# Two-layer modulated diffusion transformer with feed-forward, windowed and grouped-query attention

A Trainium2 kernel in Tile, and a series of changes to it. Each change is traced through the code, then its result is given.

The kernel keeps the transposed activations in `hT` and runs, per layer, a feed-forward block, an attention block and a second feed-forward block. `PE` does three-product matmuls on split weights that `emit_split` puts into the seven `w` slots, and `resid` adds the `proj_out` results into `hT` scaled by a gate. The modulation vectors come from `w_ada`: modules 0 and 1 at the start, others in 16 quanta each that `ada_step` runs between `ffn` matmul groups, or as streamed items inside `attention`. After a module's last quantum, `ada_total` (for `ada_step` modules alone) and `ada_columns` are queued by `later` and run when `tick` has advanced `clock` far enough, or at a `flush`; `derived` then fills `gsc` and `hgt`. Callbacks so placed fix the program order in which a module is written and read, and Tile orders accesses by that program order.

## The inputs

The reference program's inputs, by name, type and shape:

~~~text
x: float32 [1, 256, 1024]
c: float32 [1, 1024]
ctx: float32 [1, 256, 1024]
c_ctx: float32 [1024]
w_ada: float32 [2, 1024, 9216]
b_ada: float32 [2, 9216]
norm_g: float32 [2, 3, 1024]
ffn1_up: float32 [2, 1024, 5632]
ffn1_down: float32 [2, 2816, 1024]
ffn2_up: float32 [2, 1024, 5632]
ffn2_down: float32 [2, 2816, 1024]
w_in: float32 [2, 1024, 1792]
w_out: float32 [2, 1024, 1024]
na_rpb: float32 [2, 4, 15, 31]
pool_w: float32 [2, 4, 64, 64]
pool_scale: float32 [2, 256]
q_norm_g: float32 [2, 64]
k_norm_g: float32 [2, 64]
final_g: float32 [1024]
~~~

## The kernel

This version passes the check below. Parts that the changes do not touch are left out, as marked.

~~~python
from contextlib import ExitStack
import numpy as np
import concourse.bass as bass
import concourse.tile as tile
from concourse import mybir
from concourse._compat import with_exitstack
F32 = mybir.dt.float32
F32R = mybir.dt.float32r
I32 = mybir.dt.int32
AF = mybir.ActivationFunctionType
ALU = mybir.AluOpType
AX = mybir.AxisListType
D = 1024
KD = 8
TX = 256
NT = 512
DFF = 2816
NEG = -1.0e30
EPS = 1e-6
RSQRT_MAGIC = 1597463007.0 - 4194304.0
FPARTS = [(0, 8), (8, 6), (14, 8)]
RAW_BUFS = 3
NA_LOOK = 5
GQA_LOOK = 3
LOOKS = (((0, 6),), ((0, 6),))
ADAQ = lambda nc: nc.sync
ADA_AHEAD = 2
ADA_RATE = 1.3
ADA_TOT = 22.0
T2K = 12
W_BUFS = 7
@with_exitstack
def dit_kernel(
    ctx: ExitStack,
    tc: tile.TileContext,
    x, c, ctx_in, c_ctx, w_ada, b_ada, norm_g,
    ffn1_up, ffn1_down, ffn2_up, ffn2_down, w_in, w_out,
    na_rpb, pool_w, pool_scale, q_norm_g, k_norm_g, final_g,
    k_ident, k_rot, k_rope, k_mask, k_pool, k_edge,
    out,
):
    nc = tc.nc
    PSUM = bass.MemoryType.PSUM
    const = ctx.enter_context(tc.tile_pool(name="const", bufs=1))
    rawp = ctx.enter_context(tc.tile_pool(name="rawp", bufs=RAW_BUFS))
    wp = ctx.enter_context(tc.tile_pool(name="wp", bufs=W_BUFS))
    actp = ctx.enter_context(tc.tile_pool(name="actp", bufs=2))
    tmp = ctx.enter_context(tc.tile_pool(name="tmp", bufs=3))
    small = ctx.enter_context(tc.tile_pool(name="small", bufs=3))
    dramp = ctx.enter_context(tc.tile_pool(name="dramp", bufs=1, space=bass.MemoryType.DRAM))
    ps_mm = ctx.enter_context(tc.tile_pool(name="ps_mm", bufs=5, space=PSUM))
    ps_aux = ctx.enter_context(tc.tile_pool(name="ps_aux", bufs=2, space=PSUM))
    ps_ada = ctx.enter_context(tc.tile_pool(name="ps_ada", bufs=1, space=PSUM))
    PE, ACT, DVE, POOL, SP = nc.tensor, nc.scalar, nc.vector, nc.gpsimd, nc.sync
    hT = const.tile([128, KD, NT], F32, name="hT")
    ident = const.tile([128, 128], F32, name="ident")
    rot = const.tile([128, 128], F32, name="rot")
    rope = const.tile([128, 2, TX], F32, name="rope")
    mask = const.tile([128, 64], mybir.dt.uint32, name="mask")
    ones = const.tile([128, 1], F32, name="ones")
    hind = const.tile([128, 2], F32, name="hind")
    colsA = const.tile([128, 112], F32, name="colsA")
    colsB = const.tile([128, 112], F32, name="colsB")
    sc = const.tile([128, KD, 32], F32, name="sc")
    modT = const.tile([128, 144, 2], F32, name="modT")
    gsc = const.tile([128, 6, KD, 2], F32, name="gsc")
    hgt = const.tile([128, 4, KD, 2], F32, name="hgt")
    bm = const.tile([128, 2048], F32, name="bm")
    edge = const.tile([128, 2, 4, 8], F32, name="edge")
    pwbd = const.tile([128, 2, 128], F32, name="pwbd")
    def mm_bank(dt=F32):
        return ps_mm.tile([128, 512], dt, tag="mm", name="mm")
    def aux_bank():
        return ps_aux.tile([128, 512], F32, tag="aux", name="aux")
    pending = []
    clock = [0.0]
    def later(us, fn):
        pending.append([clock[0] + us, fn])
    def tick(us):
        clock[0] += us
        while True:
            ready = [p for p in pending if p[0] <= clock[0]]
            if not ready:
                return
            p = min(ready, key=lambda q: q[0])
            pending.remove(p)
            p[1]()
    def flush():
        while pending:
            p = min(pending, key=lambda q: q[0])
            pending.remove(p)
            p[1]()
# ... lines 93 to 95 left out
    def add_main(src3, shape, splits):
        stream.append(("main", src3, shape, splits))
    def add_ada(g, k):
        stream.append(("ada", g, k))
    extra = []
    borrowed = set()
    def emit_load():
        item = stream[st["load"]]
        if item[0] == "main" and extra:
            borrowed.add(st["load"])
            raw = extra.pop(0)
        else:
            st["raws"] += 1
            raw = rawp.tile([128, 2048], F32, tag="raw", name="raw")
        if item[0] == "main":
            _, src, shape, _ = item
            n = shape[0] * shape[1]
            dst = raw[:, 0:n].rearrange("p (a b) -> p a b", a=shape[0])
            if isinstance(src, list):
                w = shape[1] // len(src)
                for i, s in enumerate(src):
                    SP.dma_start(out=dst[:, :, i * w:(i + 1) * w], in_=s)
            else:
                SP.dma_start(out=dst, in_=src)
        else:
            _, g, k = item
            m0, m1 = 2 * g, 2 * g + 1
            if m0 // 9 == m1 // 9:
                SP.dma_start(out=raw, in_=w_ada[m0 // 9, k * 128:(k + 1) * 128, (m0 % 9) * D:(m0 % 9) * D + 2 * D])
            else:
                for i, m in enumerate((m0, m1)):
                    SP.dma_start(out=raw[:, i * D:(i + 1) * D], in_=w_ada[m // 9, k * 128:(k + 1) * 128, (m % 9) * D:(m % 9) * D + D])
        slots[("raw", st["load"])] = raw
        st["load"] += 1
    raw_wants = []
    def loads():
        while raw_wants and st["raws"] < RAW_BUFS:
            st["raws"] += 1
            raw_wants.pop(0)()
        while st["load"] < len(stream) and (st["raws"] < RAW_BUFS or stream[st["load"]][0] == "main" and extra):
            emit_load()
    ada_ps = {}
    def ada_quantum(g, k, raw):
        if k == 0:
            ada_ps[g] = ps_ada.tile([128, 512], F32, tag="ada", name="ada")
        ps = ada_ps[g]
        for j in range(4):
            PE.matmul(out=ps[32 * j:32 * j + 32, :], lhsT=sc[:, k, :], rhs=raw[:, j * 512:(j + 1) * 512], start=(k == 0), stop=(k == KD - 1))
        st["raws"] -= 1
        loads()
        if k == KD - 1:
            sb = ada_rows(ada_ps.pop(g))
            later(5.0, lambda: ada_columns(sb, [2 * g, 2 * g + 1], 2))
    ada_load, ada_todo = [], []
    def ada_step():
        st["due"] = st.get("due", 0) + (2 if not ada_todo or ada_todo[0][0] == 2 else ADA_RATE)
        while st["due"] >= 1:
            st["due"] -= 1
            ada_one()
    def ada_one():
        while ada_load and len(ada_todo) < ADA_AHEAD + 1:
            m, h, k = ada_load.pop(0)
            raw = tmp.tile([128, 512], F32, tag="t2k", bufs=T2K, name="ada_raw")
            ADAQ(nc).dma_start(out=raw, in_=w_ada[m // 9, k * 128:(k + 1) * 128, m % 9 * D + h * 512:m % 9 * D + (h + 1) * 512])
            ada_todo.append((m, h, k, raw))
        if not ada_todo or len(ada_todo) <= ADA_AHEAD and ada_load:
            return
        m, h, k, raw = ada_todo.pop(0)
        if h + k == 0:
            st["out"] += 1
            ada_ps["acc"] = wp.tile([128, 2, D], F32, tag="w", name="ada_acc")
        acc = ada_ps["acc"]
        for s in range(2):
            o, col = acc[:, s, h * 512:(h + 1) * 512], sc[:, k, s:s + 1]
            if k == 0:
                ACT.activation(out=o, in_=raw, func=AF.Copy, scale=col)
            else:
                DVE.scalar_tensor_tensor(out=o, in0=raw, scalar=col, in1=o, op0=ALU.mult, op1=ALU.add)
        if h == 1 and k == KD - 1:
            later(5.0 if m == 2 else ADA_TOT, lambda: ada_total(m, acc))
    def ada_total(m, acc):
        ps = ps_ada.tile([128, 512], F32, tag="ada", name="ada")
        for j in range(4):
            PE.matmul(out=ps[32 * j:32 * j + 32, :].rearrange("p (s f) -> p s f", s=2), lhsT=ones.to_broadcast([128, 32]),
                      rhs=acc[:, :, j * 256:(j + 1) * 256], start=True, stop=True)
        st["out"] -= 1
        tick(0.86)
        sb = ada_rows(ps)
        later(5.0, lambda: ada_columns(sb, [m], 1))
        pump()
    def ada_rows(ps):
        sb = tmp.tile([128, 512], F32, tag="t2k", bufs=T2K, name="adasb")
        ACT.copy(out=sb, in_=ps)
        return sb
    def ada_columns(sb, ms, n):
        tp = aux_bank()
        sel = ident.rearrange("p (j w) -> p j w", j=4)[:, :, 0:n]
        for q in range(4):
            PE.matmul(out=tp[:, q * 4 * n:(q + 1) * 4 * n].rearrange("p (j s) -> p j s", j=4), lhsT=sb[:, q * 128:(q + 1) * 128], rhs=sel, start=True, stop=True)
        for i, m in enumerate(ms):
            l, mod = divmod(m, 9)
            sl = modT[:, l * 72 + mod * 8:l * 72 + mod * 8 + 8, :]
            if n == 1:
                v, o = tp[:, 0:16].rearrange("p (s q j) -> p j q s", s=2, q=2), sl.rearrange("p (j q) s -> p j q s", j=4)
            else:
                v, o = tp[:, 0:32].rearrange("p (q j s) -> p j q s", q=4, j=4)[:, 2 * i:2 * i + 2], sl.rearrange("p (j q) s -> p j q s", j=2)
            bsrc = (colsB if l else colsA)[:, mod * 8:mod * 8 + 8].rearrange("p (j q) -> p j q", j=o.shape[1])
            DVE.tensor_tensor(out=o, in0=v, in1=bsrc[:, :, :, None].to_broadcast(list(o.shape)), op=ALU.add)
            derived(l, mod)
    def derived(l, mod):
        sl = modT[:, l * 72 + mod * 8:l * 72 + mod * 8 + 8, :]
        i = mod // 3
        if mod % 3 == 1:
            o = 72 + i * 8
            DVE.scalar_tensor_tensor(
                out=gsc[:, l * 3 + i], in0=sl, scalar=1.0,
                in1=(colsB if l else colsA)[:, o:o + 8, None].to_broadcast([128, 8, 2]), op0=ALU.add, op1=ALU.mult)
        elif mod in (2, 8):
            DVE.tensor_scalar(out=hgt[:, l * 2 + (mod == 8)], in0=sl, scalar1=0.5, scalar2=None, op0=ALU.mult)
    def next_main(force=False):
        while (force or not st.get("hold")) and st["split"] < len(stream) and stream[st["split"]][0] == "ada" and ("raw", st["split"]) in slots:
            _, g, k = stream[st["split"]]
            raw = slots.pop(("raw", st["split"]))
            st["split"] += 1
            later(0.0, lambda g=g, k=k, raw=raw: ada_quantum(g, k, raw))
        return ("raw", st["split"]) in slots and stream[st["split"]][0] == "main"
    def run_ada():
        i = st["split"]
        if i < len(stream) and stream[i][0] == "ada" and st.get("sub", 0) == 0 and ("raw", i) in slots:
            _, g, k = stream[i]
            st["split"] += 1
            ada_quantum(g, k, slots.pop(("raw", i)))
            tick(0.93)
            return True
        return False
    def emit_split(between=None):
        if not next_main(True):
            tick(0.0)
            assert next_main(True)
        i, j = st["split"], st.get("sub", 0)
        _, src, shape, splits = stream[i]
        raw = slots[("raw", i)]
        a, b = shape
        v = raw[:, 0:a * b].rearrange("p (a b) -> p a b", a=a)
        sl = splits[j](v)
        n0, n1 = sl.shape[1], sl.shape[2]
        w = wp.tile([128, 2, 1024], F32R, tag="w", name="w")
# ... lines 243 to 252 left out
        if j == len(splits):
            slots.pop(("raw", i))
            if i not in borrowed:
                st["raws"] -= 1
            i, j = i + 1, 0
# ... lines 258 to 262 left out
    def pump():
        while st["out"] < st["look"] and next_main():
            emit_split()
    def take():
        while st["nslot"] <= st["take"]:
            emit_split()
        s = slots.pop(("w", st["take"]))
        st["take"] += 1
        return s
    def done(n=1):
        st["out"] -= n
        pump()
    MM = {512: 0.2138, 256: 0.1079}
    def mm3(ps, pairs, n, start, stop):
        last = len(pairs) - 1
        for i, ((wh, wl), (ah, al)) in enumerate(pairs):
            PE.matmul(out=ps, lhsT=wh, rhs=ah, start=start and i == 0, stop=False)
            PE.matmul(out=ps, lhsT=wh, rhs=al, start=False, stop=False)
            PE.matmul(out=ps, lhsT=wl, rhs=ah, start=False, stop=stop and i == last)
            tick(3 * MM[n])
    def wcol(slot, k, j):
        return slot[0][:, k, j * 128:(j + 1) * 128], slot[1][:, k, j * 128:(j + 1) * 128]
    def acol(a, k, lo, hi):
        return a[:, 0, k, lo:hi], a[:, 1, k, lo:hi]
    accs = {}
    adds = []
    def acc_chunk(vs, k):
        lo, hi = vs[0] * TX, vs[-1] * TX + TX
        if k == 0:
            if 0 in vs:
                accs["sum"] = tmp.tile([128, NT], F32, tag="acc", bufs=1, name="acc")
# ... lines 294 to 297 left out
        sq = tmp.tile([128, NT], F32, tag="t2k", bufs=T2K, name="sq")[:, 0:hi - lo]
# ... lines 299 to 302 left out
        else:
            acc = accs["sum"]
            adds.append(lambda: DVE.tensor_tensor(out=acc[:, lo:hi], in0=acc[:, lo:hi], in1=sq, op=ALU.add))
            later(0.9, lambda: adds and adds.pop(0)())
    def rsqrt(ps, n, scale):
        vv = small.tile([128, 40], F32, tag="rs_v", name="rs_v")[:, 0:n]
        y = small.tile([128, 40], F32, tag="rs_y", name="rs_y")[:, 0:n]
        t = small.tile([128, 40], F32, tag="rs_t", name="rs_t")[:, 0:n]
        DVE.tensor_scalar(out=vv, in0=ps, scalar1=0.5 * scale, scalar2=0.5 * EPS, op0=ALU.mult, op1=ALU.add)
        DVE.tensor_scalar(out=y.bitcast(I32), in0=vv.bitcast(I32), scalar1=-0.5, scalar2=RSQRT_MAGIC, op0=ALU.mult, op1=ALU.add)
        for _ in range(3):
# ... lines 314 to 316 left out
            else:
                DVE.tensor_tensor(out=t, in0=y, in1=y, op=ALU.mult)
                DVE.tensor_tensor(out=t, in0=t, in1=vv, op=ALU.mult)
            DVE.scalar_tensor_tensor(out=y, in0=t, scalar=1.5, in1=y, op0=ALU.subtract, op1=ALU.mult, reverse0=True)
        return y
    rstds = {}
    def stat(v):
        while adds:
            adds.pop(0)()
        ps = aux_bank()
# ... lines 327 to 331 left out
    def spread(v):
        rb = aux_bank()
        for tb in range(2):
            PE.matmul(out=rb[:, tb * 128:(tb + 1) * 128], lhsT=rstds[v][:, tb:tb + 1].to_broadcast([128, 128]), rhs=ident, start=True, stop=True)
        return rb
    def apply(v, i, a, pace=0.0, rb=None):
        rb = rb or spread(v)
        cols = slice(v * TX, v * TX + TX)
        l, n = divmod(i, 3)
        ts = {}
        def low(k):
            ah, al = acol(a, k, v * TX, v * TX + TX)
            sh = modT[:, l * 72 + 3 * n * 8 + k, v:v + 1]
            if k not in ts:
                return
            DVE.scalar_tensor_tensor(out=al, in0=ts.pop(k), scalar=sh, in1=ah.bitcast(F32), op0=ALU.add, op1=ALU.subtract)
        def step(k):
            if k < KD:
                t = ts[k] = tmp.tile([128, TX], F32, tag="nt", bufs=3, name="nt")
                DVE.scalar_tensor_tensor(out=t, in0=hT[:, k, cols], scalar=gsc[:, i, k, v:v + 1], in1=rb[:, 0:TX], op0=ALU.mult, op1=ALU.mult)
                ACT.activation(out=acol(a, k, v * TX, v * TX + TX)[0], in_=t, func=AF.Identity, bias=modT[:, l * 72 + 3 * n * 8 + k, v:v + 1])
            if k:
                low(k - 1)
        nxt = [0]
        def upto(k):
            while nxt[0] <= min(k, KD):
                nxt[0] += 1
                step(nxt[0] - 1)
# ... lines 360 to 366 left out
    def act_tile(dt=F32R):
        t = actp.tile([128, 8192], dt, tag="act", name="act")
        return t.rearrange("p (s k t) -> p s k t", s=2, k=KD)
    def resid(ps, k, v, gate):
        cols = slice(v * TX, v * TX + TX)
        DVE.scalar_tensor_tensor(out=hT[:, k, cols], in0=ps, scalar=gate[:, k, v:v + 1], in1=hT[:, k, cols], op0=ALU.mult, op1=ALU.add)
    def halves(both):
        return (0, 1) if both else (0,)
    def proj_out(src, kl, ppair, gate, both, final, after):
        n = NT if both else TX
        nsl = KD // ppair
        for i in range(nsl - 2 if final else nsl):
            s = take()
            pss = [mm_bank() for _ in range(ppair)]
            for k in range(kl):
                for j in range(ppair):
                    mm3(pss[j][:, 0:n], [(wcol(s, k, j), src(k, 0, n))], n, k == 0, k == kl - 1)
            for j in range(ppair):
                for v in halves(both):
                    resid(pss[j][:, v * TX:v * TX + TX], ppair * i + j, v, gate)
                if final:
                    acc_chunk(halves(both), ppair * i + j)
            done()
            ada_step()
        if not final:
            return
        sl = [take() for _ in range(2)]
        for v in halves(both):
            for i in range(2):
                for j in range(ppair):
                    ch = ppair * (nsl - 2 + i) + j
                    ps = mm_bank()
                    mm3(ps[:, 0:TX], [(wcol(sl[i], k, j), src(k, v * TX, v * TX + TX)) for k in range(kl)], TX, True, True)
                    resid(ps[:, 0:TX], ch, v, gate)
                    acc_chunk((v,), ch)
            after(v)
        st["out"] -= 2
        later(6.0, pump)
    def boundary(i):
        a = {}
        did = {}
        def go(v):
            if ("go", v) not in did:
                st_(v)
                did["go", v] = True
                if "t" not in a:
                    a["t"] = act_tile()
                did[v] = apply(v, i, a["t"], 0.8)
        def st_(v):
            if ("st", v) not in did:
                did["st", v] = True
                stat(v)
        def after(v):
            later(1.4, lambda: st_(v))
            later(3.5, lambda: go(v))
        def need(v, k):
            go(v)
            did[v](k + 1)
        a["need"] = need
        return a, after
# ... lines 427 to 436 left out
    def up_evac(pa, pb, g, m, nm, lo, hi):
        shp = "p (m t) -> p m t"
        n = nm * (hi - lo)
        s = tmp.tile([128, 512], F32, tag="t2k", bufs=T2K, name="sil")
        u = tmp.tile([128, 512], F32, tag="t2k", bufs=T2K, name="gf")
        ACT.activation(out=s[:, 0:n], in_=pa[:, 0:n], func=AF.Silu)
        def rest():
            DVE.tensor_tensor(out=u[:, 0:n], in0=s[:, 0:n], in1=pb[:, 0:n], op=ALU.mult)
            uv = u[:, 0:n].rearrange(shp, m=nm)
            gh, gl = g[:, 0, m:m + nm, lo:hi], g[:, 1, m:m + nm, lo:hi]
            ACT.copy(out=gh, in_=uv)
            DVE.tensor_tensor(out=gl, in0=uv, in1=gh.bitcast(F32), op=ALU.subtract)
        return rest
    def ffn(a, gate, both, after, split_first, prep=None, mods=()):
        n = NT if both else TX
        ada_load.extend((m, h, k) for m in mods for h in range(2) for k in range(KD))
        for pi, (f0, nf) in enumerate(FPARTS):
            if pi == 1 and prep:
                prep()
            g = act_tile()
            m = 0
            if "products" in a and pi == 0:
                pss = a["products"]()
                for i in range(2):
                    up_evac(pss[2 * i], pss[2 * i + 1], g, i, 1, 0, n)()
                m = 2
            elif pi == 0 and split_first:
                sl = [take() for _ in range(4)]
                by_halves((sl[0::2], sl[1::2]), a, both, lambda v, pss: up_evac(pss[0], pss[1], g, 0, 2, v * TX, v * TX + TX)())
                m = 2
            while m < nf:
                pa, pb = mm_bank(), mm_bank()
                s = take()
                mm3(pa[:, 0:n], [(wcol(s, k, 0), acol(a["t"], k, 0, n)) for k in range(KD)], n, True, True)
                rest = up_evac(pa, pb, g, m, 1, 0, n)
                done()
                ada_step()
                s = take()
                mm3(pb[:, 0:n], [(wcol(s, k, 0), acol(a["t"], k, 0, n)) for k in range(KD)], n, True, True)
                rest()
                done()
                ada_step()
                m += 1
            proj_out(lambda k, lo, hi, g=g: acol(g, k, lo, hi), nf, 1, gate, both, pi == 2, after)
    def ffn_stream(up, down):
        c0 = lambda v: v[:, :, 0:128]
        c1 = lambda v: v[:, :, 128:256]
        for f0, nf in FPARTS:
            for fj in range(f0 * 128, (f0 + nf) * 128, 128):
                srcs = [up[:, o + fj:o + fj + 128].rearrange("(k p) f -> p k f", p=128) for o in (0, DFF)]
                add_main(srcs, (KD, 256), [c0, c1])
            for dp in range(4):
                add_main(down[f0 * 128:(f0 + nf) * 128, dp * 256:(dp + 1) * 256].rearrange("(k p) d -> p k d", p=128), (nf, 256), [c0, c1])
    def attn_stream(l, ada=()):
        ada = list(ada)
        w = w_in[l]
        c0 = lambda v: v[:, :, 0:128]
        c1 = lambda v: v[:, :, 128:256]
        k0 = lambda v: v[:, 0:4, :]
        k1 = lambda v: v[:, 4:8, :]
        def blk(lo):
            return w[:, lo:lo + 256].rearrange("(k p) f -> p k f", p=128)
        def fill():
            if ada:
                add_ada(*ada.pop(0))
        add_main(blk(256), (KD, 256), [c0, c1])
        add_main(blk(1536), (KD, 256), [c0, c1])
        add_main(blk(0), (KD, 256), [c0, c1])
        add_main(blk(512), (KD, 256), [k0, k1])
        add_main(blk(768), (KD, 256), [k0, k1])
        for j in range(2):
            srcs = [w[:, 1024 + t * 256 + j * 128:1024 + t * 256 + j * 128 + 128].rearrange("(k p) f -> p k f", p=128) for t in range(2)]
            cc = [lambda v, i=i: v.rearrange("p k (t c) -> p (k t) c", t=2)[:, :, i * 64:(i + 1) * 64] for i in range(2)]
            add_main(srcs, (KD, 256), cc)
        for part in range(2):
            for dq in range(2):
                for _ in range((0, 4, len(ada), 0)[2 * part + dq]):
                    fill()
                src = w_out[l][part * 512:(part + 1) * 512, dq * 512:(dq + 1) * 512].rearrange("(k p) d -> p k d", p=128)
                add_main(src, (4, 512), [lambda v: v[:, :, 0:256], lambda v: v[:, :, 256:512]])
    def attn_prep(l):
        if l == 0:
            ACT.dma_start(out=mask, in_=k_mask)
            ACT.dma_start(out=rot, in_=k_rot)
            ACT.dma_start(out=edge, in_=k_edge)
            ACT.dma_start(out=rope, in_=k_rope.rearrange("s p t -> p s t"))
        POOL.memset(bm, NEG)
        POOL.memset(pwbd, 0.0)
        for g in range(4):
            p0 = 64 * (g % 2)
            SP.dma_start(out=pwbd[p0:p0 + 64, g // 2, p0:p0 + 64], in_=pool_w[l, g])
        tab = dramp.tile([4, 64, 465], F32, tag="tab", name="tab")
        SP.dma_start(out=tab, in_=bass.AP(tensor=na_rpb.tensor, offset=l * 4 * 465, ap=[[465, 4], [0, 64], [1, 465]]))
        def go():
            braw = rawp.tile([128, 2048], F32, tag="raw", name="braw")
            bv = braw.rearrange("p (t h k) -> p t h k", t=2, h=4)
            for r in range(4):
                for h in range(4):
                    src = bass.AP(tensor=tab.tensor, offset=tab.offset + h * 64 * 465 + (7 - r) * 31 + 15, ap=[[464, 64], [31, 4], [1, 64]])
                    POOL.dma_start(out=bv[64 * (r % 2):64 * (r % 2) + 64, r // 2, h, :].rearrange("p (a b) -> p a b", a=4), in_=src)
            def ready():
                DVE.copy_predicated(
                    out=bm.rearrange("p (t k) -> p t k", k=64),
                    mask=mask[:, None, :].to_broadcast([128, 32, 64]),
                    data=braw.rearrange("p (t k) -> p t k", k=64))
                st["raws"] -= 1
                loads()
            later(15.0, ready)
        raw_wants.append(go)
    qng = lambda l: colsB[:, 108 + l:109 + l]
    kng = lambda l: colsB[:, 110 + l:111 + l]
    def attention(l, a, both):
# ... lines 549 to 551 left out
        B = actp.tile([128, 8192], F32, tag="act", name="qkv")
        o0 = [0]
        def carve(n, pat, **kw):
            r = B[:, o0[0]:o0[0] + n].rearrange(pat, **kw)
            o0[0] += n
            return r
# ... lines 558 to 563 left out
        A = a["t"]
        bmv = bm.rearrange("p (t h k) -> p t h k", t=2, h=4)
        O = [None]
        sl = [take() for _ in range(4)]
        def key_tile():
            st["out"] += 1
            return wp.tile([128, 4, 512], F32R, tag="w", name="K")
        K = {("na", hp): key_tile() for hp in range(2)}
        def split_keys(kt, src, lo, hi):
            for i in range(2):
                for p0 in (0, 64):
                    ACT.copy(out=kt[p0:p0 + 64, i, lo:hi], in_=src[64 * i:64 * i + 64])
            for i in range(2):
                r = slice(64 * i, 64 * i + 64)
                DVE.tensor_tensor(out=kt[r, 2, lo:hi], in0=src[r], in1=kt[r, i, lo:hi].bitcast(F32), op=ALU.subtract)
        def split_queries(dst, src, scale=None):
            for i in range(2):
                r, o = slice(64 * i, 64 * i + 64), slice(64 - 64 * i, 128 - 64 * i)
# ... lines 582 to 588 left out
        def rotate(q, n):
# ... lines 590 to 593 left out
            t = tmp.tile([128, 512], F32, tag="t2k", bufs=T2K, name="rot_t")
# ... lines 595 to 597 left out
            def add():
                DVE.tensor_tensor(out=q, in0=q, in1=tv, op=ALU.add)
            later(1.5, add)
        ksq = tmp.tile([128, 512], F32, tag="t2k", bufs=T2K, name="ksq")
# ... lines 602 to 628 left out
        Q = {}
        for j in range(2):
# ... lines 631 to 633 left out
            for v in halves(both):
                if v:
                    q = tmp.tile([128, 512], F32R, tag="t2k", bufs=T2K, name="qst")
# ... lines 637 to 654 left out
        pmd = [tmp.tile([128, 512], F32, tag="t2k", bufs=T2K, name="pmd") for _ in range(2)]
        for b in range(2):
            ACT.dma_start(out=pmd[b].rearrange("p (g t) -> p g t", g=4), in_=k_pool[b])
        rq8 = small.tile([128, 40], F32, tag="rq8", bufs=1, name="rq8")
        PT = {}
        def queries(br, kind, hs):
            v, c = int(br == "c"), hs[0]
            if (kind, v, c) not in Q:
                q = tmp.tile([128, 512], F32R, tag="t2k", bufs=T2K, name="qst").rearrange("p (i t) -> p i t", i=2)
                split_queries(q, qc[:, c, v * TX:v * TX + TX])
                Q[kind, v, c] = q
            return Q[kind, v, c]
        def scores(br, kind, hs, t):
# ... lines 668 to 672 left out
            S = [mm_bank() for _ in hs]
# ... lines 674 to 684 left out
        def soft(br, kind, h, t, S):
            n = 1 if br == "x" else 2
            w = 512 // n
            nm = small.tile([128, 8], F32, tag="nm", bufs=6, name="nm")
            P = tmp.tile([128, 512], F32, tag="t2k", bufs=T2K, name="P")
# ... lines 690 to 699 left out
            def norm():
                DVE.reciprocal(out=nm[:, 4:4 + n], in_=nm[:, 2:2 + n])
                for i in range(n):
                    DVE.tensor_scalar(out=P[:, i * w:(i + 1) * w], in0=P[:, i * w:(i + 1) * w], scalar1=nm[:, 4 + i:5 + i], scalar2=None, op0=ALU.mult)
            return P, norm
        def flip(br, kind, hs, t, Ps):
            nkb = 4 if br == "x" else 2
            for h, (P, _) in zip(hs, Ps):
                key = (br, kind, h // 2)
                if key not in PT:
                    PT[key] = [wp.tile([128, 2, nkb, TX], F32, tag="w", name="PT"), 0]
# ... lines 711 to 724 left out
                if PT[key][1] == nkb:
                    if O[0] is None:
                        ready.append(key)
                    else:
                        later(0.9, lambda key=key: pv(*key))
        ready = []
        missing = [0]
# ... lines 732 to 748 left out
        def run(jobs, fill):
            prev = None
            for n, job in enumerate(jobs + [None]):
                if prev:
                    for _, norm in prev[1]:
                        norm()
                cur = (job, scores(*job)) if job else None
                fill()
                if prev:
# ... lines 758 to 763 left out
        def rest_in():
            yield from token_major(u, nb)
            qst.append(mm_bank())
            for j in range(2):
                sl = [take(), take()]
                for i in range(2):
# ... lines 770 to 772 left out
                    for k in range(KD):
                        mm3(ps[:, 0:nx], [((wq[0][:, k], wq[1][:, k]), acol(A, k, 0, nx))], nx, k == 0, k == KD - 1)
                        if k % 2 == 1 and k < KD - 1:
                            yield
                    done()
                    ACT.activation(out=qc[:, cchunk, 0:nx], in_=ps[:, 0:nx], func=AF.Copy, scale=qng(l))
                    sq = tmp.tile([128, 512], F32, tag="t2k", bufs=T2K, name="qsq")
                    ACT.activation(out=sq[:, 0:nx], in_=ps[:, 0:nx], func=AF.Square)
                    def qstat(sq=sq, cchunk=cchunk):
                        for tb in range(nb):
                            o = tb * 8 + cchunk
                            PE.matmul(out=qst[0][:, o:o + 5:4], lhsT=sq[:, tb * 128:(tb + 1) * 128], rhs=hind, start=True, stop=True)
                    later(3.0, qstat)
                    yield
                later(3.0, lambda j=j: rotate(qc[:, 2 * j:2 * j + 2, 0:TX], 2))
        gate = modT[:, l * 72 + 40:l * 72 + 48, :]
        def rest_out():
# ... lines 790 to 800 left out
        def pooled(v):
            ps = mm_bank()
            pv_ = ps.rearrange("p (c t) -> p c t", c=2)
            for g in range(4):
# ... lines 805 to 807 left out
                for tb in range(2):
                    PE.matmul(out=o[:, tb * 128:(tb + 1) * 128], lhsT=ug[tb], rhs=pmd[tb][:, g * 128:(g + 1) * 128], start=(g < 2 and tb == 0), stop=False)
                PE.matmul(out=o[:, 128:136], lhsT=ug[0], rhs=edge[:, 0, g, :], start=False, stop=False)
                PE.matmul(out=o[:, 120:128], lhsT=ug[1], rhs=edge[:, 1, g, :], start=False, stop=(g >= 2))
            tick(1.7)
            y = tmp.tile([128, 512], F32, tag="t2k", bufs=T2K, name="y")
            ACT.copy(out=y, in_=ps)
            def fin():
                ps2 = mm_bank()
                for ch in range(2):
                    PE.matmul(out=ps2[:, ch * TX:(ch + 1) * TX], lhsT=pwbd[:, ch, :], rhs=y[:, ch * TX:(ch + 1) * TX], start=True, stop=True)
                for ch in range(2):
                    s = colsB[:, 104 + 2 * l + ch:105 + 2 * l + ch]
# ... lines 821 to 823 left out
                missing[0] -= 1
            later(3.0, fin)
        def steps(gen, us):
            t0 = clock[0]
            while clock[0] < t0 + us:
                if next(gen, "end") == "end":
                    return
        st["look"] = NA_LOOK
        st["hold"] = True
        gen = rest_in()
        run([("x", "na", (2 * hp, 2 * hp + 1), t) for hp in range(2) for t in range(2)], lambda: steps(gen, 2.6))
# ... lines 835 to 841 left out
        def rq_ready():
            rq = rsqrt(qst[0][:, 0:nb * 8], nb * 8, 1.0 / 64)
            DVE.tensor_scalar(out=rq8[:, 0:nb * 8], in0=rq, scalar1=0.125, scalar2=None, op0=ALU.mult)
        later(3.5, rq_ready)
        first = [lambda key=key: pv(*key) for key in ready] + [lambda v=v: pooled(v) for v in halves(both)]
        missing[0] = len(first) + (2 if both else 0)
        gen = rest_out()
        started = [0]
        def fill():
# ... lines 851 to 853 left out
            started[0] += 1
            if started[0] % 2 and started[0] > 2 or not run_ada():
                if not missing[0]:
                    steps(gen, 1.2)
            pump()
        if not both:
            for _ in range(2):
                first.pop(0)()
        jobs = [("c", "na", (2 * hp, 2 * hp + 1), 0) for hp in range(2)] if both else []
        jobs += [("x", "gqa", (c4, c4 + 4), t) for c4 in range(4) for t in range(2)]
        if both:
            jobs += [("c", "gqa", (c4, c4 + 4), 0) for c4 in range(4)]
        run(jobs, fill)
        for _ in gen:
            pass
        flush()
        st["out"] -= 1
        st["hold"] = False
        def look(n):
            st["look"] = n
            pump()
        for us, n in LOOKS[l]:
            later(us, lambda n=n: look(n))
        tick(0.0)
        return O[0]
    def w_out_phase(l, O, both, after):
        gate = modT[:, l * 72 + 40:l * 72 + 48, :]
        proj_out(lambda k, lo, hi: acol(O, 4 + k, lo, hi), 4, 2, gate, both, True, after)
    ada_all = [[(g, k) for k in range(KD)] for g in range(9)]
    ffn_stream(ffn1_up[0], ffn1_down[0])
    attn_stream(0, ada_all[3])
    ffn_stream(ffn2_up[0], ffn2_down[0])
    ffn_stream(ffn1_up[1], ffn1_down[1])
    attn_stream(1, ada_all[8])
    ffn_stream(ffn2_up[1], ffn2_down[1])
    with tc.manual_schedule():
        rowsA = tmp.tile([128, 512], F32, tag="t2k", bufs=T2K, name="rowsA")[:, 0:128]
        r128 = lambda ap: ap.rearrange("(r f) -> r f", f=128)
        xin = actp.tile([128, 8192], F32, tag="act", name="xin")
        xv = xin[:, 0:4096].rearrange("p (b d) -> p b d", b=4)
        for b in range(4):
            SP.dma_start(out=xv[:, b, :], in_=(x, ctx_in)[b // 2][0, b % 2 * 128:(b % 2 + 1) * 128, :])
        ACT.dma_start(out=ident, in_=k_ident)
        ACT.dma_start(out=rowsA[96:104, :], in_=r128(c[0]))
        ACT.dma_start(out=rowsA[104:112, :], in_=r128(c_ctx))
        POOL.dma_start(out=rowsA[0:72, :], in_=r128(b_ada[0]))
        POOL.dma_start(out=rowsA[72:96, :], in_=norm_g[0].rearrange("n (r f) -> (n r) f", f=128))
        extra += [xin[:, 4096:6144], xin[:, 6144:8192]]
        def half_load(h, k2):
            raw = xv[:, 2 * k2 - 4:2 * k2 - 2, :].rearrange("p b d -> p (b d)") if h and k2 > 1 else rawp.tile([128, 2048], F32, tag="raw", name="raw")
            for i in range(2):
                r0 = (2 * k2 + i) * 128
                SP.dma_start(out=raw[:, i * D:(i + 1) * D].rearrange("p (m f) -> p m f", m=2),
                             in_=w_ada[0, r0:r0 + 128, 0:2 * D].rearrange("p (m f) -> p m f", m=2)[:, :, h * 512:(h + 1) * 512])
            return raw
        st["raws"] = RAW_BUFS
        halves_raw = {k2: half_load(0, k2) for k2 in range(3)}
        DVE.memset(ones, 1.0)
        warm = small.tile([128, 8], F32, tag="nm", bufs=6, name="nm")
# ... lines 913 to 917 left out
        def load_pair(v, k2):
# ... lines 919 to 924 left out
            sq = tmp.tile([128, 512], F32, tag="t2k", bufs=T2K, name="sq0")
# ... lines 926 to 929 left out
            else:
                acc = accs["pair"]
                DVE.tensor_tensor(out=acc, in0=acc, in1=sq, op=ALU.add)
        def half_ada(ps, h, k2, raw):
            for i in range(2):
                for m in range(2):
                    j = 2 * i + m
                    PE.matmul(out=ps[32 * j:32 * j + 32, :], lhsT=sc[:, 2 * k2 + i, :], rhs=raw[:, j * 512:(j + 1) * 512],
                              start=(k2 == 0), stop=(k2 == 3))
        def half_finish(ps, h, between=None):
            sb = tmp.tile([128, 512], F32, tag="t2k", bufs=T2K, name="adasb")
# ... lines 941 to 945 left out
            for q in range(4):
                PE.matmul(out=tp[:, q * 8:(q + 1) * 8].rearrange("p (j s) -> p j s", j=4), lhsT=sb[:, q * 128:(q + 1) * 128], rhs=sel, start=True, stop=True)
            mods = modT[:, 0:16, :].rearrange("p (m c) s -> p m c s", m=2)[:, :, 4 * h:4 * h + 4]
            bias = colsA[:, 0:16].rearrange("p (m c) -> p m c", m=2)[:, :, 4 * h:4 * h + 4]
            v = tp[:, 0:32].rearrange("p (q i m s) -> p i m q s", q=4, i=2, m=2)
            part = small.tile([128, 40], F32, tag="rs_t", name="part")[:, 0:16].rearrange("p (m q s) -> p m q s", m=2, q=4)
            DVE.tensor_tensor(out=part, in0=v[:, 0], in1=bias[:, :, :, None].to_broadcast([128, 2, 4, 2]), op=ALU.add)
            DVE.tensor_tensor(out=mods, in0=v[:, 1], in1=part, op=ALU.add)
            DVE.scalar_tensor_tensor(out=gsc[:, 0, 4 * h:4 * h + 4], in0=mods[:, 1], scalar=1.0,
                                     in1=colsA[:, 72 + 4 * h:76 + 4 * h, None].to_broadcast([128, 4, 2]), op0=ALU.add, op1=ALU.mult)
        psA = ps_ada.tile([128, 512], F32, tag="ada", name="ada")
        for k2 in range(2):
# ... lines 958 to 983 left out
        rbs = [spread(v) for v in range(2)]
        ups = [apply(v, 0, a["t"], None, rbs[v]) for v in range(2)]
        def chunks(ks):
            for k in ks:
# ... lines 988 to 992 left out
        def first():
            ps = [mm_bank() for _ in range(4)]
            def dense(i, ks):
                for k in ks:
                    for j in (2 * i, 2 * i + 1):
                        mm3(ps[j], [(wcol(sl[j], k, 0), acol(a["t"], k, 0, NT))], NT, k == 0, k == KD - 1)
# ... lines 999 to 1002 left out
            psB = ps_ada.tile([128, 512], F32, tag="ada", name="ada")
# ... lines 1004 to 1014 left out
                done(2)
            return ps
        a["products"] = first
        def late_cols():
            rowsB = tmp.tile([128, 512], F32, tag="t2k", bufs=T2K, name="rowsB")[:, 0:128]
            SP.dma_start(out=rowsB[0:72, :], in_=r128(b_ada[1]))
            SP.dma_start(out=rowsB[72:96, :], in_=norm_g[1].rearrange("n (r f) -> (n r) f", f=128))
            SP.dma_start(out=rowsB[96:104, :], in_=r128(final_g))
            SP.dma_start(out=rowsB[104:108, :], in_=pool_scale.rearrange("l (r f) -> (l r) f", f=128))
            for i in range(2):
                SP.dma_start(out=rowsB[108:110, i * 64:(i + 1) * 64], in_=q_norm_g)
                SP.dma_start(out=rowsB[110:112, i * 64:(i + 1) * 64], in_=k_norm_g)
            def turn():
                pb = aux_bank()
                PE.transpose(pb[:, 0:112], rowsB[0:112, :], ident[0:112, 0:112])
                DVE.tensor_copy(out=colsB, in_=pb[:, 0:112])
            later(20.0, turn)
        later(25.0, late_cols)
        for l in range(2):
            both = l == 0
            nxt, after = boundary(3 * l + 1)
            ffn(a, hgt[:, 2 * l], True, after, True, lambda l=l: attn_prep(l), (13, 14, 15) if l else (2, 3, 4, 5, 8))
            O = attention(l, nxt, both)
            nxt2, after2 = boundary(3 * l + 2)
            w_out_phase(l, O, both, after2)
            if not both:
                flush()
            if l == 0:
                a, after3 = boundary(3)
                ffn(nxt2, hgt[:, 1], True, after3, True, None, (9, 10, 11, 12))
            else:
                ffn(nxt2, hgt[:, 3], False, lambda v: None, True)
        flush()
        stat(0)
        rf = rstds[0]
        res = actp.tile([128, 8192], F32, tag="act", name="res")
        rv = res[:, 0:2048].rearrange("p (b d) -> p b d", b=2)
        gv = res[:, 2048:4096].rearrange("p (k t) -> p k t", k=KD)
        for k in range(KD):
            ACT.activation(out=gv[:, k, :], in_=hT[:, k, 0:TX], func=AF.Copy, scale=colsB[:, 96 + k:97 + k])
        for hd in range(2):
            for b in range(2):
                ps = mm_bank()
                for j in range(4):
                    PE.transpose(ps[:, j * 128:(j + 1) * 128], gv[:, 4 * hd + j, b * 128:(b + 1) * 128], ident)
                DVE.tensor_scalar(out=rv[:, b, hd * 512:(hd + 1) * 512], in0=ps, scalar1=rf[:, b:b + 1], scalar2=None, op0=ALU.mult)
                SP.dma_start(out=out[0, b * 128:(b + 1) * 128, hd * 512:(hd + 1) * 512], in_=rv[:, b, hd * 512:(hd + 1) * 512])
def _constants():
    ident = np.eye(128, dtype=np.float32)
    rot = np.zeros((128, 128), np.float32)
    for f in range(128):
# ... lines 1066 to 1071 left out
    inv = (np.float32(10000.0) ** (-np.arange(0, 32, 2, dtype=np.float32) / np.float32(32))).astype(np.float32)
    ar = (pos // 64).astype(np.float32)[:, None] * inv[None]
    ac = (pos % 64).astype(np.float32)[:, None] * inv[None]
    head = np.concatenate([ar, ar, ac, ac], axis=1)
    ang = np.concatenate([head, head], axis=1).T
    rope = np.stack([np.cos(ang), np.sin(ang)]).astype(np.float32)
    col = np.arange(128) % 64
    kcol = np.arange(64)
    w0 = np.clip(col - 8, 0, 48)[:, None]
    mask = ((kcol[None] >= w0) & (kcol[None] < w0 + 16)).astype(np.uint32)
    pool = np.zeros((256, 4, 256), np.float32)
    for g, w in enumerate((2, 4, 8, 16)):
# ... lines 1084 to 1090 left out
_INS = ['x', 'c', 'ctx', 'c_ctx', 'w_ada', 'b_ada', 'norm_g', 'ffn1_up', 'ffn1_down', 'ffn2_up', 'ffn2_down',
        'w_in', 'w_out', 'na_rpb', 'pool_w', 'pool_scale', 'q_norm_g', 'k_norm_g', 'final_g']
_CONST = ['k_ident', 'k_rot', 'k_rope', 'k_mask', 'k_pool', 'k_edge']
_OUTS = [((1, 256, 1024), 'float32')]
def kernel(**inputs):
# ... lines 1096 to 1100 left out
    for name in _INS + _CONST:
        a = np.ascontiguousarray(inputs[name] if name in inputs else consts[name])
        arrays[f"in_{name}_dram"] = a
        args.append(nc.dram_tensor(f"in_{name}_dram", a.shape, mybir.dt.from_np(a.dtype), kind="ExternalInput").ap())
    for i, (shape, dtype) in enumerate(_OUTS):
        dt = mybir.dt.from_np(np.dtype(dtype))
        args.append(nc.dram_tensor(f"out_{i}_dram", shape, dt, kind="ExternalOutput").ap())
# ... lines 1108 to 1113 left out
~~~

## The check

Each version is built for the chip and then run in the instruction-level simulator with its race detector on. The run must end, and the outputs must be finite and agree with the reference within bounds. A version can fail by a data race (a PSUM bank conflict among them), a semaphore race, a deadlock, NaN or inf, wrong values, a read of memory that it has not written, or a refusal by the build. The simulator fills memory that was never written with NaN and refuses most reads of bytes that still belong to an earlier tile. Tile gives a tile its slot at its first write; tiles of one tag take their slots in the order in which the code first writes them, while other ready work may be reordered; a deadlock over slots is found when the kernel is built.

## Change 1, to the kernel above

~~~diff
--- before.py
+++ after.py
@@ -25,7 +25,8 @@
 LOOKS = (((0, 6),), ((0, 6),))
 ADAQ = lambda nc: nc.sync
 ADA_AHEAD = 2
-ADA_RATE = 1.3
+MODS = ((2, 3, 4, 5, 6, 7), (8, 9, 10, 11, 12), (13, 14, 15, 16, 17))
+ADA_RATE = 1.7
 ADA_TOT = 22.0
 T2K = 12
 W_BUFS = 7
@@ -172,7 +173,7 @@
             else:
                 DVE.scalar_tensor_tensor(out=o, in0=raw, scalar=col, in1=o, op0=ALU.mult, op1=ALU.add)
         if h == 1 and k == KD - 1:
-            later(5.0 if m == 2 else ADA_TOT, lambda: ada_total(m, acc))
+            later(5.0 if m in (2, 8) else ADA_TOT, lambda: ada_total(m, acc))
     def ada_total(m, acc):
         ps = ps_ada.tile([128, 512], F32, tag="ada", name="ada")
         for j in range(4):
@@ -881,10 +882,10 @@
         proj_out(lambda k, lo, hi: acol(O, 4 + k, lo, hi), 4, 2, gate, both, True, after)
     ada_all = [[(g, k) for k in range(KD)] for g in range(9)]
     ffn_stream(ffn1_up[0], ffn1_down[0])
-    attn_stream(0, ada_all[3])
+    attn_stream(0)
     ffn_stream(ffn2_up[0], ffn2_down[0])
     ffn_stream(ffn1_up[1], ffn1_down[1])
-    attn_stream(1, ada_all[8])
+    attn_stream(1)
     ffn_stream(ffn2_up[1], ffn2_down[1])
     with tc.manual_schedule():
         rowsA = tmp.tile([128, 512], F32, tag="t2k", bufs=T2K, name="rowsA")[:, 0:128]
@@ -1033,7 +1034,7 @@
         for l in range(2):
             both = l == 0
             nxt, after = boundary(3 * l + 1)
-            ffn(a, hgt[:, 2 * l], True, after, True, lambda l=l: attn_prep(l), (13, 14, 15) if l else (2, 3, 4, 5, 8))
+            ffn(a, hgt[:, 2 * l], True, after, True, lambda l=l: attn_prep(l), MODS[2 * l])
             O = attention(l, nxt, both)
             nxt2, after2 = boundary(3 * l + 2)
             w_out_phase(l, O, both, after2)
@@ -1041,7 +1042,7 @@
                 flush()
             if l == 0:
                 a, after3 = boundary(3)
-                ffn(nxt2, hgt[:, 1], True, after3, True, None, (9, 10, 11, 12))
+                ffn(nxt2, hgt[:, 1], True, after3, True, None, MODS[1])
             else:
                 ffn(nxt2, hgt[:, 3], False, lambda v: None, True)
         flush()
~~~

The change moves modules 6, 7, 16 and 17 from the attention streams into per-`ffn` lists `MODS`, shifts module 8 to the second `ffn`, raises `ADA_RATE` to 1.7 and shortens module 8's `ada_total` delay. Two things are to be checked: whether `hgt[:, 1]` is written before that `ffn`'s first `resid` reads it, and whether each `ffn` finishes its list before `attention` needs the slots.

`ffn` makes 12 `ada_step` calls before its first `resid`, two for each m from 2 to 7. `MODS[1]` begins with 8. The first call adds 2 because `ada_todo` is empty and later ones add 1.7, so 2 + 9 × 1.7 = 17.3 covers module 8's 16 quanta by call ten. Each call follows a group of 8 × 3 × 0.2138 = 5.13. `ada_total`, 5.0 later, runs by the end of group eleven, and `ada_columns`, 5.0 after that, by the end of group twelve. `resid` follows a thirteenth group, so `hgt[:, 1]` is written first.

One `ffn` makes 12 + 8 + 12 + 8 + 16 + 6 = 62 calls. `MODS[0]` has 96 quanta: 16 in eight calls, then 48 × 1.7 = 81.6 covers the other 80 by call 56. Module 7's `ada_total`, 22.0 later, falls in group 61. The other lists have 80 quanta, done by call 47 since 2 + 46 × 1.7 = 80.2. No `ada_acc` or `ada_raw` is held when `attention` starts, and modules 6, 7, 16 and 17 precede `boundary(2)` and `boundary(5)`.

Verdict: it passes the check.

Result: the version passed the check.

## Change 2, on top of change 1

~~~diff
--- before.py
+++ after.py
@@ -149,7 +149,7 @@
             later(5.0, lambda: ada_columns(sb, [2 * g, 2 * g + 1], 2))
     ada_load, ada_todo = [], []
     def ada_step():
-        st["due"] = st.get("due", 0) + (2 if not ada_todo or ada_todo[0][0] == 2 else ADA_RATE)
+        st["due"] = st.get("due", 0) + (2 if not ada_todo or ada_todo[0][0] in (2, 8) else ADA_RATE)
         while st["due"] >= 1:
             st["due"] -= 1
             ada_one()
~~~

The change makes `ada_step` add 2 to `st["due"]` while module 8, as well as module 2, heads `ada_todo`. Two things are to be checked: whether `ada_columns` for module 8 writes `hgt[:, 1]` before the first `resid` of the second `ffn` reads it, and whether the faster quanta leave the `t2k` and `w` tiles first written in an order whose slots can be freed.

The second `ffn` calls `ada_step` 12 times before its first `resid`. The first call adds 2 because `ada_todo` is empty, and each further call adds 2 while module 8 is at the head, so eight calls run its 16 quanta. `ada_total`, 5.0 later, runs at the end of the ninth group of 5.13; `ada_columns` runs at the end of the tenth. `resid` follows a thirteenth group, so `derived` has stored `hgt[:, 1]`.

`ada_one` refills only while `len(ada_todo) < ADA_AHEAD + 1`. At any rate three `ada_raw` tiles are live at most, and a popped one gets both its readers in the same call. With `s`, `u` and one `adasb` that makes six of twelve `t2k` slots.

Module 8's accumulator gets its last reader from `ada_total` in group nine, before call nine opens module 9's. Later modules need at least nine groups of 3.85 or more for 16 quanta, longer than `ADA_TOT` = 22.0, so two accumulators are live at most. Five `w` slots remain, and the `ffn` loop takes one at a time with `done()` behind it.

Verdict: it passes the check.

Result: the version passed the check.

## Change 3, to the kernel above

~~~diff
--- before.py
+++ after.py
@@ -172,7 +172,7 @@
             else:
                 DVE.scalar_tensor_tensor(out=o, in0=raw, scalar=col, in1=o, op0=ALU.mult, op1=ALU.add)
         if h == 1 and k == KD - 1:
-            later(5.0 if m == 2 else ADA_TOT, lambda: ada_total(m, acc))
+            later(ADA_TOT, lambda: ada_total(m, acc))
     def ada_total(m, acc):
         ps = ps_ada.tile([128, 512], F32, tag="ada", name="ada")
         for j in range(4):
~~~

The change gives module 2 the same `ADA_TOT` delay of 22.0 before `ada_total` that every other `ada_step` module has, in place of 5.0. Two things are to be checked: whether `hgt[:, 0]` is written by `derived` before the first `resid` in `proj_out` of the first `ffn` reads it, and whether the `w` slots suffice while module 2's `ada_acc` is held longer beside module 3's.

Module 2 has 16 quanta. The first `ada_step` adds 2 because `ada_todo` is empty, and the next ones add 2 while module 2 is at the head, so call eight runs the last quantum. Each call follows a group of 8 pairs × 3 × 0.2138 = 5.13. Four more groups reach 20.52, and the third pair of the thirteenth group, the first one in `proj_out`, reaches 22.45, where `ada_total` runs. It ticks 0.86 and queues `ada_columns` for 23.31 + 5.0 = 28.31. Five pairs remain in the group, which ends at 26.5. `resid` is emitted there and reads `gate[:, k, v:v + 1]` of `hgt[:, 0]`; the store in `derived` comes after it in program order. The read meets memory that has not been written.

Module 3's `ada_acc` opens at call nine, while module 2's is still held. Module 3 needs more than twelve calls at 1.3, so no third accumulator joins them. Five of the seven `w` slots stay for splits, and each `take()` in the loop is followed by `done()`. The slots suffice; the gate does not.

Verdict: it reads memory that it has not written, or goes out of bounds.

Result: the version read memory that it had not written, or went out of bounds.

~~~text
RuntimeError: Attempt to read data for sbuf tensor hgt_96 (id: 18) accessed memory that's uninitialized
~~~

## Change 4, on top of change 2

~~~diff
--- before.py
+++ after.py
@@ -882,10 +882,10 @@
         proj_out(lambda k, lo, hi: acol(O, 4 + k, lo, hi), 4, 2, gate, both, True, after)
     ada_all = [[(g, k) for k in range(KD)] for g in range(9)]
     ffn_stream(ffn1_up[0], ffn1_down[0])
-    attn_stream(0)
+    attn_stream(0, ada_all[3])
     ffn_stream(ffn2_up[0], ffn2_down[0])
     ffn_stream(ffn1_up[1], ffn1_down[1])
-    attn_stream(1)
+    attn_stream(1, ada_all[8])
     ffn_stream(ffn2_up[1], ffn2_down[1])
     with tc.manual_schedule():
         rowsA = tmp.tile([128, 512], F32, tag="t2k", bufs=T2K, name="rowsA")[:, 0:128]
@@ -1042,7 +1042,7 @@
                 flush()
             if l == 0:
                 a, after3 = boundary(3)
-                ffn(nxt2, hgt[:, 1], True, after3, True, None, MODS[1])
+                ffn(nxt2, hgt[:, 1], True, after3, True, None, (9, 10, 11, 12))
             else:
                 ffn(nxt2, hgt[:, 3], False, lambda v: None, True)
         flush()
~~~

The change restores `ada_all[3]` and `ada_all[8]` to the attention streams and gives the second `ffn` modules 9 to 12 in place of `MODS[1]`, keeping `MODS[0]` and `MODS[2]`. Two things are to be checked: whether every module, 8 included, is still computed before `modT`, `gsc` or `hgt` is read, and whether modules listed twice rewrite their `modT` columns without disturbing a reader.

`MODS[0]` lists modules 2 to 7, the second `ffn` now gets 9 to 12, and `MODS[2]` lists 13 to 17. `ada_quantum` hands `[2 * g, 2 * g + 1]` to `ada_columns`, so `ada_all[3]` yields 6 and 7 and `ada_all[8]` yields 16 and 17. The opening half loads fill `modT[:, 0:16, :]`, modules 0 and 1. The union is 0 to 7 and 9 to 17. `derived(0, 8)` is the call whose `hgt[:, l * 2 + (mod == 8)]` is `hgt[:, 1]`, and it is never reached. The second `ffn` passes `hgt[:, 1]` as its gate, and after the up groups its first `proj_out` reads `gate[:, 0, 0:1]` in `resid`. That column has not been written.

Modules 6 and 7 are first stored from the first `ffn`, whose 96 quanta end by call 56. The streamed quanta then store the same columns of `modT` and `gsc[:, 2]` from the same products of `sc` and `w_ada` and the same bias. A reader finds values equal up to rounding on either side of the second store; 16 and 17 repeat the pattern. The duplicates are harmless, and the missing module 8 breaks the version.

Verdict: it reads memory that it has not written, or goes out of bounds.

Result: the version read memory that it had not written, or went out of bounds.

~~~text
RuntimeError: Attempt to read data for sbuf tensor hgt_96 (id: 18) accessed memory that's uninitialized
~~~

## Change 5, on top of change 2

~~~diff
--- before.py
+++ after.py
@@ -26,7 +26,7 @@
 ADAQ = lambda nc: nc.sync
 ADA_AHEAD = 2
 MODS = ((2, 3, 4, 5, 6, 7), (8, 9, 10, 11, 12), (13, 14, 15, 16, 17))
-ADA_RATE = 1.7
+ADA_RATE = 1.3
 ADA_TOT = 22.0
 T2K = 12
 W_BUFS = 7
@@ -173,7 +173,7 @@
             else:
                 DVE.scalar_tensor_tensor(out=o, in0=raw, scalar=col, in1=o, op0=ALU.mult, op1=ALU.add)
         if h == 1 and k == KD - 1:
-            later(5.0 if m in (2, 8) else ADA_TOT, lambda: ada_total(m, acc))
+            later(5.0 if m == 2 else ADA_TOT, lambda: ada_total(m, acc))
     def ada_total(m, acc):
         ps = ps_ada.tile([128, 512], F32, tag="ada", name="ada")
         for j in range(4):
~~~

The change sets `ADA_RATE` back to 1.3 and gives module 8 the `ADA_TOT` delay of 22.0 before `ada_total`, leaving 5.0 for module 2 alone. Two things are to be checked: whether `hgt[:, 1]` is written before the first `resid` of the second `ffn` reads it, and whether the `ada_step` calls of the first `ffn` finish all six modules of `MODS[0]` before `attention` starts.

The first `ffn` makes 62 `ada_step` calls and `w_out_phase` two more. Eight calls run module 2's 16 quanta; the other 56 add 56 × 1.3 = 72.8, so 88 of the 96 quanta of `MODS[0]` are run when the second `ffn` begins. There six calls finish module 7, since 0.8 + 6 × 1.3 = 8.6. Six of the twelve calls before the first `resid` are left for module 8, which runs 12 of its 16 quanta. `hgt[:, 1]` is unwritten at that `resid`, even before the 22.0 counts. This fault is the later of two.

After the 62 calls of the first `ffn`, 16 + 70 = 86 quanta are run, so module 7 has 6 of its 16. `derived(0, 7)` writes `gsc[:, 2]`, and it needs all 16. In `w_out_phase`, `after(0)` queues `go(0)` at 3.5, and the v = 1 pass ticks 16 × 3 × 0.1079 = 5.18. `apply(0, 2, ...)` is thus entered before the second `ffn`, and its `step(0)` reads `gsc[:, 2, 0, 0:1]`, memory not yet written.

Verdict: it reads memory that it has not written, or goes out of bounds.

Result: the version read memory that it had not written, or went out of bounds.

~~~text
RuntimeError: Attempt to read data for sbuf tensor gsc_95 (id: 17) accessed memory that's uninitialized
~~~

## Change 6, on top of change 2

~~~diff
--- before.py
+++ after.py
@@ -1042,7 +1042,7 @@
                 flush()
             if l == 0:
                 a, after3 = boundary(3)
-                ffn(nxt2, hgt[:, 1], True, after3, True, None, MODS[1])
+                ffn(nxt2, hgt[:, 1], True, after3, True, None, (9, 10, 11, 12))
             else:
                 ffn(nxt2, hgt[:, 3], False, lambda v: None, True)
         flush()
~~~

The change passes modules 9 to 12 to the second `ffn` in place of `MODS[1]`, which also lists module 8. Two things are to be checked: whether module 8 is computed elsewhere so that `hgt[:, 1]` is written before `resid` reads it, and whether the `modT` and `gsc` entries of modules 9 and 10 are ready when `boundary(3)` applies them.

`MODS[0]` holds modules 2 to 7 and `MODS[2]` holds 13 to 17; `attn_stream(0)` and `attn_stream(1)` carry no `ada` items in the version it starts from. Modules 0 and 1 come from the opening half loads into `modT[:, 0:16, :]`. With 9 to 12 for the second `ffn`, the modules computed are 0 to 7 and 9 to 17. `hgt[:, 1]` is stored by `derived(0, 8)`, where `l * 2 + (mod == 8)` is 1, so that store is never issued. The second `ffn` takes `hgt[:, 1]` as `gate`, and `resid` in its first `proj_out` reads `gate[:, 0, 0:1]` after 12 `ada_step` calls. The operand has not been written.

Modules 9 and 10 have 32 quanta. The first call adds 2 and the rest add 1.7, and 2 + 18 × 1.7 = 32.6, so call 19 runs the last of them. `ada_total` follows 22.0 later and `ada_columns` another 5.0 after its tick of 0.86, within six groups of 5.13. `after3` is reached only behind call 62, so `boundary(3)` would find both ready. The gate of module 8 is read long before that.

Verdict: it reads memory that it has not written, or goes out of bounds.

Result: the version read memory that it had not written, or went out of bounds.

~~~text
RuntimeError: Attempt to read data for sbuf tensor hgt_96 (id: 18) accessed memory that's uninitialized
~~~
